# A change to a kernel

A Trainium2 kernel in Tile for eight cores. Each change is traced through the code before it is run; then its result is given, and at the end why.

## The inputs

From the reference program:

~~~python
D_MODEL = 1024
BATCH = 1
SEQ = 512
DEPTH = 2
GRID_W = 64
CTX_LEN = 256
HEAD_DIM = 64
MIX_W = D_MODEL
POOL_W = MIX_W // 4
POOL_WINDOWS = (2, 4, 8, 16)
POOL_GW = POOL_W // len(POOL_WINDOWS)
ATT_W = MIX_W // 2
ATT_HEADS = ATT_W // HEAD_DIM
ATT_KV_HEADS = max(1, ATT_HEADS // 4)
ATT_GROUP = ATT_HEADS // ATT_KV_HEADS
ATT_KV_W = ATT_KV_HEADS * HEAD_DIM
WINDOW = 128
ATT_BLOCK = 128
HG_VW = MIX_W - POOL_W - ATT_W
HG_HEADS = HG_VW // HEAD_DIM
HG_DK = HEAD_DIM
HG_DV = HEAD_DIM
HG_KW = HG_HEADS * HG_DK
HG_CHUNK = 64
IN_SIZES = (POOL_W, ATT_W, ATT_KV_W, ATT_KV_W, HG_KW, HG_KW, HG_KW, HG_VW, HG_VW)
IN_W = sum(IN_SIZES)
D_FF = 4 * D_MODEL
ROPE_BASE = 10000.0
EPS = 1e-6
NEG_BIG = -1e30
kernel_name = "hybrid_pool_swa_hgrn2_prefix_dit"
_drawn_inputs = setup_float32
def setup_float32(seed: int = 0) -> dict:
    key = jax.random.key(0)
    ks = jax.random.split(key, 20)
    nrm = lambda k, shape, s: jax.random.normal(k, shape, jnp.float32) * s
    return {
        'x': nrm(ks[0], (BATCH, SEQ, D_MODEL), 1.0),
        'c': nrm(ks[1], (BATCH, D_MODEL), 1.0),
        'ctx': nrm(ks[2], (BATCH, CTX_LEN, D_MODEL), 1.0),
        'c_ctx': nrm(ks[3], (D_MODEL,), 1.0),
        'w_ada': nrm(ks[4], (DEPTH, D_MODEL, 6 * D_MODEL), D_MODEL ** -0.5),
        'b_ada': nrm(ks[5], (DEPTH, 6 * D_MODEL), 0.02),
        'norm1_w': 1.0 + nrm(ks[6], (DEPTH, D_MODEL), 0.1),
        'w_in': nrm(ks[7], (DEPTH, D_MODEL, IN_W), D_MODEL ** -0.5),
        'pool_w': nrm(ks[8], (DEPTH, len(POOL_WINDOWS), POOL_GW, POOL_GW), POOL_GW ** -0.5),
        'pool_scale': 1.0 + nrm(ks[9], (DEPTH, POOL_W), 0.1),
        'attn_sink': nrm(ks[10], (DEPTH, ATT_HEADS), 0.5),
        'hg_lower': nrm(ks[11], (DEPTH, 2, HG_KW), 0.5),
        'hg_norm_w': 1.0 + nrm(ks[12], (DEPTH, HG_DV), 0.1),
        'w_out': nrm(ks[13], (DEPTH, MIX_W, D_MODEL), MIX_W ** -0.5),
        'norm2_w': 1.0 + nrm(ks[14], (DEPTH, D_MODEL), 0.1),
        'w_mlp1': nrm(ks[15], (DEPTH, D_MODEL, D_FF), D_MODEL ** -0.5),
        'w_mlp2': nrm(ks[16], (DEPTH, D_FF, D_MODEL), D_FF ** -0.5),
        'final_norm_w': 1.0 + nrm(ks[17], (D_MODEL,), 0.1),
    }
def setup_float32(seed=0):
    import zlib
    import numpy as np
    out = dict(_drawn_inputs(seed))
    spreads = {}
    factors = {'attn_sink': 8.0, 'hg_lower': 8.0}
    for name, (base, spread) in spreads.items():
        noise = np.random.default_rng([zlib.crc32(name.encode()), seed]).standard_normal(out[name].shape)
        drawn = base * np.exp(spread * noise) if base else spread * noise
        out[name] = __import__('jax').numpy.asarray(drawn.astype(out[name].dtype))
    for name, factor in factors.items():
        out[name] = (out[name] * factor).astype(out[name].dtype)
    return out
def setup_inputs():
    return {k: jnp.asarray(v).astype(jnp.bfloat16) for k, v in setup_float32(0).items()}
~~~

## The kernel

This version passes the check below. Parts that the changes do not touch are left out, as marked.

~~~python
from concourse import mybir, bass
import numpy as np
import ml_dtypes
AF = mybir.ActivationFunctionType
ALU = mybir.AluOpType
AX = mybir.AxisListType
BF = mybir.dt.bfloat16
F32 = mybir.dt.float32
U16 = mybir.dt.uint16
G8 = [list(range(8))]
ALL = ("core_a", "core_b", "hbm")
EPS = 1e-6
CH = 32
BIG = 1e36
def input_shard_spec():
    return {
        "x": (None, ALL, None),
        "ctx": (None, ALL, None),
        "w_ada": (None, None, ALL),
        "b_ada": (None, ALL),
        "w_mlp1": (None, None, ALL),
        "w_mlp2": (None, ALL, None),
        "attn_sink": (None, ALL),
        "hg_lower": (None, None, ("core_a", "core_b")),
        "pool_scale": (None, ALL),
    }
# ... lines 27 to 78 left out
def _mask_consts():
    s = np.arange(128)[:, None]
    t = np.arange(128)[None, :]
    same = s // CH == t // CH
    return np.stack([same & (s <= t), same & (s >= t)], 1).astype(np.uint16).reshape(128, 256)
# ... lines 84 to 99 left out
def kernel(tc, ins, outs):
    nc = tc.nc
    act, dve, pool_e, pe = nc.scalar, nc.vector, nc.gpsimd, nc.tensor
    pid = nc.sync.partition_id()
    track = {"on": False}
    class Seq:
        def __init__(self, eng, key):
            self.eng, self.key = eng, key
        def __getattr__(self, name):
            f = getattr(self.eng, name)
            def call(*a, **k):
                r = f(*a, **k)
                if track["on"]:
                    prev = track.get(self.key)
                    if prev is not None:
                        tc.add_manual_dep(r.ins, prev.ins.name, mybir.DependencyInfo(mybir.DependencyClass.NoSync, mybir.DependencyReason.SCHED_ONLY), reason="order")
                    track[self.key] = r
                return r
            return call
    act, dve, pe = Seq(nc.scalar, "act"), Seq(nc.vector, "dve"), Seq(nc.tensor, "pe")
    act.preload_act_table_set("natural_log_exp_and_others")
    with tc.sbuf_pool(name="sb", bufs=1) as sb, tc.psum_pool(name="ps", bufs=1) as ps:
        cnt = [0]
        inlayer = [None]
        def T(shape, dt=BF, name="t", tag=None, bufs=None):
            cnt[0] += 1
            if tag is None:
                if inlayer[0] is None:
                    tag = "%s_%d" % (name, cnt[0])
                else:
                    base = name if name != "t" else "%s_%s_%s" % (name, "x".join(map(str, shape)), "f" if dt == F32 else "b")
                    n = inlayer[0].get(base, 0)
                    inlayer[0][base] = n + 1
                    tag = "%s_%d" % (base, n)
            return sb.tile(shape, dt, name=tag if inlayer[0] is None else "%s_%d" % (name, cnt[0]), tag=tag, bufs=bufs)
        def P1():
            return ps.tile([128, 512], F32, name="p1", tag="p1", bufs=2)
        def PT1():
            return ps.tile([128, 512], F32, name="pt", tag="pt", bufs=1)
        def PJ():
            return ps.tile([128, 512], F32, name="pj", tag="pj", bufs=2)
        def P2():
            return ps.tile([128, 1024], F32, name="p2", tag="p2", bufs=1)
        junk = ps.tile([128, 512], F32, name="junk", tag="junk", bufs=1)
        def dep(a, b):
            tc.add_manual_dep(a.ins, b.ins.name, mybir.DependencyInfo(mybir.DependencyClass.Sync, mybir.DependencyReason.DATA), reason="paced")
        def fill(n):
            for _ in range(n):
                pe.matmul(junk[:], lhsT=ident, rhs=cb[:, 0:512], start=True, stop=True)
        def warm(n, after, src=None):
            if track["on"]:
                return
            with tc.high_priority(offset=-3000):
                for _ in range(n):
                    r = cb[:, 0:512] if src is None else src
                    m = pe.matmul(junk[:, 0:r.shape[1]], lhsT=ident, rhs=r, start=True, stop=True)
                    dep(m, after)
        gate_inst = [None]
        def ld(out, in_):
            i = nc.sync.dma_start(out=out, in_=in_)
            if gate_inst[0] is not None:
                dep(i, gate_inst[0])
        wada0 = T([128, 8, 768], name="wada", tag="wada")
        def ld_wada(w, l, j):
            ld(w[:, :, j * 256:(j + 1) * 256], ins["w_ada"][l, :, j * 256:(j + 1) * 256].rearrange("(k p) c -> p k c", p=128))
# ... lines 165 to 179 left out
        def C(n):
            return cb[:, off[n][0]:off[n][0] + off[n][1]]
# ... lines 182 to 186 left out
        VT = T([128, 44], F32)
        def load_ada1():
            w = T([128, 8, 768], name="wada", tag="wada")
            for j in range(3):
                ld_wada(w, 1, j)
            wada.append(w)
        Wqk, Wn, Wg, Wo, W1, W2 = [], [], [], [], [], []
        sinkT, plw, vecs_in = [], [], []
        def col(l, o, n):
            return ins["w_in"][l][:, bass.ds(o, n)].rearrange("(k p) c -> p k c", p=128)
        def load_qk(l):
            a = T([128, 8, 128], name="wqk", tag="wqk")
            ld(a[:, :, 0:64], col(l, pid * 64 + 256, 64))
            ld(a[:, :, 64:128], col(l, (pid // 4) * 64 + 768, 64))
            Wqk.append(a)
        def load_in(l):
            wi = ins["w_in"][l]
            if l == 1:
                load_qk(l)
            b = T([128, 8, 352], name="wn", tag="wn")
            for i, (o, n) in enumerate(((1024, 64), (1280, 64), (1536, 64))):
                ld(b[:, :, i * 64:(i + 1) * 64], col(l, (pid // 2) * 64 + o, 64))
            ld(b[:, :, 192:224], col(l, pid * 32 + 1792, 32))
            ld(b[:, :, 224:288], col(l, (pid // 4) * 64 + 896, 64))
            ld(b[:, :, 288:352], col(l, (pid // 2) * 64, 64))
            Wn.append(b)
        def load_g(l):
# ... lines 214 to 229 left out
            plw.append(pw)
        def prep(l, after):
            sc, h = vecs_in[l]
            f = sinkT[l][0]
            dep(dve.tensor_copy(f[0:32, 2:3], sc[:]), after)
            dep(dve.tensor_copy(f[:, 3:4], h[:]), after)
        def load_out(l):
            o = T([128, 8, 1024], name="wo", tag="wo")
            wo = ins["w_out"][l]
            ld(o[0:64], wo[256:768, :].rearrange("(r p) c -> p r c", p=64))
            ld(o[64:96], wo[768:1024, :].rearrange("(r p) c -> p r c", p=32))
            ld(o[96:128], wo[0:256, :].rearrange("(r p) c -> p r c", p=32))
            Wo.append(o)
        def load_mlp(l):
            a = T([128, 8, 512], name="w1", tag="w1")
            ld(a[:], ins["w_mlp1"][l].rearrange("(k p) c -> p k c", p=128))
            b = T([128, 4, 1024], name="w2", tag="w2")
            ld(b[:], ins["w_mlp2"][l].rearrange("(k p) c -> p k c", p=128))
            W1.append(a), W2.append(b)
# ... lines 249 to 255 left out
        def load_consts():
            ld(cb[:], cb_d[:, :])
            ld(cf[:], cf_d[:, :])
            ld(mk[:].rearrange("p a b -> p (a b)"), mk_d[:, :])
            ld(bd[:].rearrange("p a b -> p (a b)"), bd_d[bass.ds(pid // 2, 1), :, :].rearrange("g p f -> (g p) f"))
            ld(hl[:].rearrange("p a b c -> p (a b c)"), ins["hg_lower"][:, :, :].rearrange("a b c -> (a b c)")[None, :].to_broadcast([128, 256]))
        load_qk(0)
        ld_wada(wada0, 0, 2)
        AT = T([128, 2, 6, 128], name="AT")
# ... lines 265 to 273 left out
        with tc.collective(replica_groups=G8, shared_outs=shared, sems=28) as cc:
            sems = list(cc.sems)
            def bcast(dst, src, **kw):
                s = sems.pop()
                inc = cc.remote_dma_broadcast_einops(dst, src, remote_sem=s, **kw)
                return lambda: cc.wait_inc(s, inc, acquire=[dst])
            def AG(dst, src):
                return bcast(dst, src, repeat="R p f -> S p R f")
            def AGT2(dst, src):
                ws = [bcast(dst[:, 4 * i:4 * i + 4].rearrange("p k (r t) -> p k r t", r=8), src[:, 4 * i:4 * i + 4], repeat="R p k t -> S p k R t") for i in range(2)]
                return lambda: [w() for w in ws]
            def AGT(dst, src):
                return bcast(dst[:].rearrange("p k (r t) -> p k r t", r=8), src[:], repeat="R p k t -> S p k R t")
            def sigm(r, z, tmp):
                act.activation(tmp, z, AF.Exp, scale=-1.0)
                act.activation(tmp, tmp, AF.Ln, bias=1.0)
                act.activation(r, tmp, AF.Exp, scale=-1.0)
# ... lines 291 to 293 left out
            def silu_c():
                vp = P1()
                pe.matmul(vp[:, 0:16], lhsT=Vc[:], rhs=ident[0:16, 0:16], start=True, stop=True)
                dve.tensor_scalar(cz[:], vp[:, 0:16], -43.0, None, ALU.max)
                sigm(ct[:], cz[:], ct[:])
                dve.tensor_tensor(sil[:].rearrange("p a b -> p (a b)"), cz[:], ct[:], ALU.mult)
            def vecs():
                vp = P1()
                pe.matmul(vp[:, 0:44], lhsT=Vn[:], rhs=ident[0:44, 0:44], start=True, stop=True)
                dve.tensor_copy(VT[:], vp[:, 0:44])
            bT = [VT[:, 0:6], VT[:, 6:12]]
            nw = [[VT[:, 12 + 8 * l:20 + 8 * l], VT[:, 28 + 8 * l:36 + 8 * l]] for l in range(2)]
            def ada_mm(l, p, js, after=None):
                for j in js:
                    for k in range(8):
                        m = pe.matmul(p[:, j * 2:(j + 1) * 2], lhsT=wada[l][:, k, j * 128:(j + 1) * 128], rhs=sil[:, :, k], start=(k == 0), stop=(k == 7))
                        if after is not None:
                            dep(m, after)
            def ada(l, p=None):
                if p is None:
                    p = P1()
                    ada_mm(l, p, range(6))
                m = T([128, 6, 2], name="mT")
                r = dve.tensor_tensor(m[:], p[:, 0:12].rearrange("p (j c) -> p j c", c=2), bT[l][:, :, None].to_broadcast([128, 6, 2]), ALU.add)
                w = AG(mallT[l][:], m[:].rearrange("p j c -> p (j c)"))
                return w, r
            def ada_post(l):
                m = mallT[l][:].rearrange("p r (j c) -> p (r j) c", c=2)
                r = {}
                for i in range(2):
                    A = T([128, 8, 2], F32)
                    B = T([128, 8, 2], F32)
                    dve.scalar_tensor_tensor(A[:], m[:, (3 * i + 1) * 8:(3 * i + 2) * 8, :], 1.0, nw[l][i][:, :, None].to_broadcast([128, 8, 2]), ALU.add, ALU.mult)
                    dve.tensor_copy(B[:], m[:, 3 * i * 8:(3 * i + 1) * 8, :])
                    r["A%d" % i], r["B%d" % i] = A, B
                return r
            def ada_gate(l, r, i, after=None):
                m = mallT[l][:].rearrange("p r (j c) -> p (r j) c", c=2)
                sec = m[:, (3 * i + 2) * 8:(3 * i + 3) * 8, :]
                gm = T([128, 8, 96], name="gm", tag="gm")
                pool_e.tensor_copy(gm[:, :, 0:64], sec[:, :, 0:1].to_broadcast([128, 8, 64]))
                pool_e.tensor_copy(gm[:, :, 64:96], sec[:, :, 1:2].to_broadcast([128, 8, 32]))
                g = T([96, 1024], name="gate", tag="gate%d" % (i * (1 + l)))
                for hf in range(2):
                    p = PJ()
                    for k in range(4):
                        m = pe.matmul(p[0:96, k * 128:(k + 1) * 128], lhsT=gm[:, hf * 4 + k, :], rhs=ident, start=True, stop=True)
                        if after is not None:
                            dep(m, after)
                    act.copy(g[:, hf * 512:(hf + 1) * 512], p[0:96])
                r["G%d" % i] = g
# ... lines 345 to 351 left out
            def diag_rstd(a, b):
                act.activation(st[a:b, 5:6], st[a:b, 4:5], AF.Ln, bias=epst[a:b])
                act.activation(st[a:b, 6:7], st[a:b, 5:6], AF.Exp, scale=-0.5)
                act.activation(dg[a:b, a:b], ident[a:b, a:b], AF.Identity, scale=st[a:b, 6:7])
            def rstd_fin(a, b, n=3):
                dve.reduce_sum(st[a:b, 4:5], st[a:b, 0:n], axis=AX.X)
                diag_rstd(a, b)
            def modL(dst, A, B):
                px, py = PJ(), PJ()
                h = T([128, 8, 64], name="hown")
                at = {0: (px, 0), 1: (px, 1), 4: (px, 2), 5: (px, 3), 2: (py, 0), 3: (py, 1), 6: (py, 2), 7: (py, 3)}
                for k in range(8):
                    t, o = at[k]
                    m = pe.matmul(t[:, o * 64:(o + 1) * 64], lhsT=xn[0:64, k * 128:(k + 1) * 128], rhs=dg[0:64, 0:64], start=True, stop=True)
                warm(6, m)
                ws = []
                for i in range(2):
                    for k in range(4 * i, 4 * i + 4):
                        t, o = at[k]
                        src = t[:, o * 64:(o + 1) * 64]
                        if t is px:
                            dve.tensor_scalar(h[:, k], src, A[:, k, 0:1], B[:, k, 0:1], ALU.mult, ALU.add)
                        else:
                            act.activation(h[:, k], src, AF.Identity, scale=A[:, k, 0:1], bias=B[:, k, 0:1])
                    ws.append(bcast(dst[:, 4 * i:4 * i + 4].rearrange("p k (r t) -> p k r t", r=8), h[:, 4 * i:4 * i + 4], repeat="R p k t -> S p k R t"))
                return h, lambda: [w() for w in ws]
            def modT(a, b, A, B, c, after=None):
# ... lines 379 to 381 left out
                for k in range(8):
                    m = pe.matmul(p[:, k * n:(k + 1) * n], lhsT=(xb if A is None else xn)[a:b, k * 128:(k + 1) * 128], rhs=dg[a:b, a:b], start=True, stop=True)
                    if after is not None:
                        dep(m, after)
# ... lines 386 to 395 left out
            CHK = ((0, 512), (512, 768), (768, 1024))
            def resid(p, a, b, G, last=False, chk=CHK, after=None):
                for i, (c0, c1) in enumerate(chk):
                    cs = slice(c0, c1)
                    ty = T([96, 512], F32, name="ty", tag="ty%d" % (i % 2))
                    tv = ty[a:b, 0:c1 - c0]
                    ti = dve.tensor_tensor(tv, p[i], G[a:b, cs], ALU.mult)
                    if after is not None:
                        dep(ti, after)
                    dve.tensor_tensor(xr[a:b, cs], xr[a:b, cs], tv, ALU.add)
                    if not last:
                        pool_e.tensor_copy(xn[a:b, cs], xr[a:b, cs])
                    act.activation(tv, xr[a:b, cs], AF.Square, scale=1.0 / 32, accum_out=st[a:b, i:i + 1])
# ... lines 409 to 424 left out
            mods = [ada_post(0), None]
            md = mods[0]
            wl()
            def modk(x, k, c):
                if k % 3 == 2 and c == 0:
                    return act.activation(x, x, AF.Identity, scale=md["A0"][:, k, c:c + 1], bias=md["B0"][:, k, c:c + 1])
                return dve.tensor_scalar(x, x, md["A0"][:, k, c:c + 1], md["B0"][:, k, c:c + 1], ALU.mult, ALU.add)
            for k in range(8):
                mi = modk(hTl[0][:, k, :], k, 0)
# ... lines 434 to 439 left out
            for k in range(8):
                mcs.append(modk(hTc[0][:, k, :], k, 1))
            own_l = T([128, 8, 64])
            own_c = T([128, 8, 32])
            for o, rw, c in ((own_l, raw_l, 0), (own_c, raw_c, 1)):
                n = 64 if c == 0 else 32
                pool_e.tensor_tensor(o[:], rw[:], md["A0"][:, :, c:c + 1].to_broadcast([128, 8, n]), ALU.mult)
                pool_e.tensor_tensor(o[:], o[:], md["B0"][:, :, c:c + 1].to_broadcast([128, 8, n]), ALU.add)
            def qk_lat(l):
                qkl = P1()
                for k in range(8):
                    mm = pe.matmul(qkl[:], lhsT=Wqk[l][:, k, :], rhs=hTl[0][:, k, :], start=(k == 0), stop=(k == 7))
                    if k == 0:
                        gate_inst[0] = mm
                sv, inlayer[0] = inlayer[0], None
                if l == 0:
                    load_out(0)
                load_mlp(l)
                if l == 0:
                    load_ada1()
                gate_inst[0] = None
                inlayer[0] = sv
                qb = T([128, 512], name="qb")
                qbi = act.copy(qb[:], qkl[:])
                rp = P1()
                pe.matmul(rp[:], lhsT=C("rot"), rhs=qb[:], start=True, stop=True)
                t1 = T([128, 512])
                t2 = T([128, 512])
                dve.tensor_tensor(t1[:], qb[:], C("cos"), ALU.mult)
                dve.tensor_tensor(t2[:], rp[:], C("sin"), ALU.mult)
                qT = T([64, 512], name="qT")
                kT = T([64, 512], name="kT")
                dve.tensor_tensor(qT[:], t1[0:64], t2[0:64], ALU.add)
                kTi = dve.tensor_tensor(kT[:], t1[64:128], t2[64:128], ALU.add)
                return qT, kT, kTi, mm
            def lower_bound(after):
                lb = T([128, 2, 64], F32, name="lb", tag="lb")
                oml = T([128, 2, 64], F32, name="oml", tag="oml")
                dep(dve.tensor_tensor(lb[:], hl[:, 1], hl[:, 0], ALU.subtract), after)
                dve.tensor_scalar(lb[:], lb[:], -43.0, None, ALU.max)
                sigm(lb[:], lb[:], oml[:])
                dve.tensor_scalar(oml[:], lb[:], -1.0, 1.0, ALU.mult, ALU.add)
                return lb, oml
            nextl = {}
            for l in range(2):
                inlayer[0] = nextl
                nextl = {}
                ctxq = l == 0
                nt = 96 if ctxq else 64
                md = mods[l]
                def gates(l=l, md=md, nt=nt, ctxq=ctxq):
                    gp = PJ()
                    for m in range(2):
                        for k in range(8):
                            pe.matmul(gp[:, m * 96:m * 96 + 64], lhsT=Wg[l][:, k, m * 128:(m + 1) * 128], rhs=own_l[:, k, :], start=(k == 0), stop=(k == 7))
                        if ctxq:
                            for k in range(8):
                                pe.matmul(gp[:, m * 96 + 64:m * 96 + 96], lhsT=Wg[l][:, k, m * 128:(m + 1) * 128], rhs=own_c[:, k, :], start=(k == 0), stop=(k == 7))
                    gz = T([128, 2, nt], F32, name="gz")
                    gr = T([128, 2, nt], F32, name="gr")
                    gs = T([128, 8, nt], name="gs")
                    dve.tensor_scalar(gz[:], gp[:, 0:192].rearrange("p (m t) -> p m t", m=2)[:, :, 0:nt], -43.0, None, ALU.max)
                    sigm(gr[:], gz[:], gr[:])
                    dve.scalar_tensor_tensor(gz[:], gz[:], sinkT[l][0][:, 3:4], gr[:], ALU.mult, ALU.mult)
                    for r in range(8):
                        q = (r % 4) * 32
                        pool_e.tensor_copy(gs[64:96, r, :], gz[q:q + 32, r // 4, :])
                    return gs
                if l == 1:
                    gs = gs_next
                HL, HC = hTl[0], hTc[0]
                qT, kT, kTi, qmm = qk_next if l == 1 else qk_lat(0)
                zc = T([128, 6, 192], F32, name="zc", tag="x8")
                nat = T([128, 6, 160], name="nat")
                def proj_tile(ti):
                    p = PJ()[:]
                    for k in range(8):
                        if ti < 2:
                            lh = HC[:, k, ti * 128:(ti + 1) * 128]
                        else:
                            lh = HL[:, k, (ti - 2) * 128:(ti - 1) * 128]
                        pe.matmul(p[:, 0:352], lhsT=lh, rhs=Wn[l][:, k, :], start=(k == 0), stop=(k == 7))
                    dve.tensor_scalar(zc[:, ti, :], p[:, 0:192], -43.0, None, ALU.max)
                    act.copy(nat[:, ti, :], p[:, 192:352])
                sg = T([128, 6, 192], F32, name="sg", tag="x4b")
                tmp = T([128, 6, 192], F32, name="tmp", tag="x4c")
                hq = T([128, 6, 64], name="hq")
                kk = T([128, 6, 128], name="kk")
                qt = T([128, 6, 2, 64], name="qt")
                kt = T([128, 6, 2, 64], name="kt")
                vb = T([128, 6, 4, 32], name="vb")
                ZT = T([128, 6, 2, 128], name="ZT")
                Hs = T([128, 48], F32, name="Hs")
                U = T([128, 32, 24], F32, name="U", tag="x2")
# ... lines 534 to 537 left out
                rslot = {0: 0, 1: 16, 2: 8}
                last_k = [None]
                def hg_group(g, mcs=()):
                    sl = slice(2 * g, 2 * g + 2)
                    nw = 2 if l == 0 or g == 0 else 0
                    act.activation(tmp[:, sl], zc[:, sl], AF.Exp, scale=-1.0)
                    act.activation(tmp[:, sl], tmp[:, sl], AF.Ln, bias=1.0)
# ... lines 545 to 548 left out
                        gsrc = tmp[:, sl, 64:192]
                    else:
                        fv = sg[:, sl, 64:192]
                        bc = lambda a: a[:].rearrange("p a b -> p (a b)")[:, None, :].to_broadcast([128, 2, 128])
                        dve.tensor_tensor(fv, fv, bc(oml), ALU.mult)
                        dve.tensor_tensor(fv, fv, bc(lb), ALU.add)
                        pool_e.tensor_scalar(kk[:, sl], fv, -1.0, 1.0, ALU.mult, ALU.add)
                        act.activation(gg[:, sl], fv, AF.Ln)
                        gsrc = gg[:, sl]
                    pool_e.tensor_tensor(vb[:, sl], nat[:, sl, None, 0:32].to_broadcast([128, 2, 4, 32]), C("vmask").rearrange("p (c v) -> p c v", c=4)[:, None, :, :].to_broadcast([128, 2, 4, 32]), ALU.mult)
                    yield
                    ep = P1()
                    epv = ep[:, 0:256].rearrange("p (d t c) -> p d t c", d=2, t=2)
                    for d in range(2):
                        pe.matmul(ep[:, d * 128:(d + 1) * 128], lhsT=cf[:, d * 128:(d + 1) * 128], rhs=gsrc[:, :, d * 64:(d + 1) * 64], start=True, stop=True)
                    for i in range(2):
                        pe.matmul(ep[:, 256 + i * 8:256 + (i + 1) * 8], lhsT=gsrc[:, i, :], rhs=cf[:, 256:264], start=True, stop=True)
                    yield
                    eq = T([128, 2, 2, 64], F32, name="eq", tag="eq", bufs=2)
                    ek = T([128, 2, 2, 64], F32, name="ek", tag="ek", bufs=2)
                    act.activation(ek[:], epv.rearrange("p d t c -> p t d c"), AF.Exp, scale=-gsgn)
                    act.activation(eq[:], epv.rearrange("p d t c -> p t d c"), AF.Exp, scale=gsgn)
                    ki = dve.scalar_tensor_tensor(kt[:, sl].rearrange("p t d c -> p (t d c)"), ek[:].rearrange("p t d c -> p (t d c)"), BIG, kk[:, sl].rearrange("p t c -> p (t c)"), ALU.min, ALU.mult)
                    warm(nw, ki)
                    last_k[0] = ki
                    dv = [ki]
                    for d in range(2):
                        dv.append(dve.scalar_tensor_tensor(qt[:, sl, d, :], eq[:, :, d, :], BIG, hq[:, sl, :], ALU.min, ALU.mult))
                    rs_ = rslot[g]
                    dv.append(dve.tensor_copy(Hs[0:64, 16 * g:16 * g + 16], ep[0:64, 256:272]))
                    dve.tensor_copy(Hs[64:128, 2 * rs_:2 * rs_ + 16], ep[64:128, 256:272][:, ::-1])
                    if mcs:
                        for d in dv:
                            dep(d, mcs[7])
                    yield
                    up = P1()
                    for i in range(2):
                        pe.matmul(up[:, i * 128:(i + 1) * 128], lhsT=kt[:, 2 * g + i].rearrange("p d c -> p (d c)"), rhs=vb[:, 2 * g + i].rearrange("p c v -> p (c v)"), start=True, stop=True)
                    inner = ctxq or g > 0
                    if inner:
                        zp = PJ()
                        for i in range(2):
                            pe.matmul(zp[:, i * 256:i * 256 + 128], lhsT=qt[:, 2 * g + i].rearrange("p d c -> p (d c)"), rhs=ident, start=True, stop=True)
                            pe.matmul(zp[:, i * 256 + 128:i * 256 + 256], lhsT=kt[:, 2 * g + i].rearrange("p d c -> p (d c)"), rhs=ident, start=True, stop=True)
                    yield
                    uv = up[:, 0:256].rearrange("p (c v) -> p v c", v=32)
                    act.copy(U[0:64, :, 8 * g:8 * g + 8], uv[0:64])
                    act.copy(U[64:128, :, rs_:rs_ + 8], uv[64:128][:, :, ::-1])
                    if inner:
                        act.copy(ZT[:, sl].rearrange("p t a b -> p (t a b)"), zp[:])
                        yield
                        aps = [PJ(), P1()]
                        for i in range(2):
                            for d in range(2):
                                r = slice(d * 64, d * 64 + 64)
                                pe.matmul(aps[d][:, i * 128:(i + 1) * 128], lhsT=ZT[r, 2 * g + i, 1, :], rhs=ZT[r, 2 * g + i, 0, :], start=True, stop=True)
                        yield
                        for d in range(2):
                            dve.copy_predicated(AT[:, d, sl], mk[:, None, d, :].to_broadcast([128, 2, 128]), aps[d][:, 0:256].rearrange("p (t s) -> p t s", t=2))
                def qk_ctx():
                    qkc = PT1()
                    for k in range(8):
                        pe.matmul(qkc[:, 0:256], lhsT=Wqk[l][:, k, :], rhs=HC[:, k, :], start=(k == 0), stop=(k == 7))
                    kcT = T([64, 256], name="kcT")
                    dve.tensor_copy(kcT[:], qkc[64:128, 0:256])
                    qcT = None
                    if ctxq:
                        qcT = T([64, 256], name="qcT")
                        dve.tensor_scalar(qcT[:], qkc[0:64, 0:256], 0.125, None, ALU.mult)
                    return kcT, qcT
                msrc = T([128, 8, nt], name="msrc")
                hm = T([128, 8], F32)
                last_av = [None]
                sinkf, sinkb = sinkT[l]
                def att(i, qsrc, blocks, dst):
                    n = len(blocks)
                    w_ = n * 128
                    sp = P2() if n > 2 else PJ()
                    for j, (ka, m, va) in enumerate(blocks):
                        o = sp[:, j * 128:(j + 1) * 128]
                        pe.matmul(o, lhsT=qsrc, rhs=ka, start=True, stop=m is None)
                        if m is not None:
                            pe.matmul(o, lhsT=ident, rhs=m, start=False, stop=True)
                    pe.matmul(sp[:, w_:w_ + 1], lhsT=C("avg"), rhs=sinkb[:], start=True, stop=True)
                    yield
                    dve.reduce_max(hm[:, i:i + 1], sp[:, 0:w_ + 1], axis=AX.X, negate=True)
                    den = T([128, 2], F32)
                    PW = T([128, 648], name="PW", tag="PW", bufs=3)
                    PT_ = T([128, 640], name="PT", tag="PT", bufs=2)
                    act.activation(PW[:, 0:w_ + 1], sp[:, 0:w_ + 1], AF.Exp, bias=hm[:, i:i + 1], accum_out=den[:, 0:1])
                    yield
                    dve.reciprocal(den[:, 1:2], den[:, 0:1])
                    dve.tensor_scalar(PW[:, 0:w_], PW[:, 0:w_], den[:, 1:2], None, ALU.mult)
                    yield
                    tp = PT1() if n > 2 else sp
                    tb = tp[:, 0:n * 64].bitcast(BF)
                    for j in range(n):
                        pe.transpose(tb[:, j * 128:(j + 1) * 128], PW[:, j * 128:(j + 1) * 128], ident)
                    yield
                    if i in (1, 2, 3, 5):
                        act.copy(PT_[:, 0:w_], tb[:, 0:w_])
                    else:
                        dve.tensor_copy(PT_[:, 0:w_], tb[:, 0:w_])
                    yield
                    for j, (ka, m, va) in enumerate(blocks):
                        vm = pe.matmul(tp[0:64, 384:512], lhsT=va, rhs=PT_[:, j * 128:(j + 1) * 128], start=(j == 0), stop=(j == n - 1))
                    last_av[0] = vm
                    yield
                    dve.tensor_copy(dst, tp[0:64, 384:512].rearrange("p (s t) -> p s t", t=dst.shape[2]))
                def att_lat(t):
                    bl = list(cblk)
                    if t > 0:
                        bl.append((kT[:, (t - 1) * 128:t * 128], C("mprev"), nat[:, 2 + t - 1, 32:96]))
                    bl.append((kT[:, t * 128:(t + 1) * 128], None, nat[:, 2 + t, 32:96]))
                    if t < 3:
                        bl.append((kT[:, (t + 1) * 128:(t + 2) * 128], C("mnext"), nat[:, 2 + t + 1, 32:96]))
                    return att(t, qT[:, t * 128:(t + 1) * 128], bl, msrc[0:64, 2 * t:2 * t + 2, 0:64])
                def att_ctx(t):
                    return att(4 + t, qcT[:, t * 128:(t + 1) * 128], cblk, msrc[0:64, 4 * t:4 * t + 4, 64:96])
                def hg_out(tiles, cs):
                    op = P1()
                    for n, ti in enumerate(tiles):
                        o = op[0:32, n * 128:(n + 1) * 128]
                        va = nat[:, ti, 0:32]
                        pe.matmul(o, lhsT=va, rhs=AT[:, 0, ti, :], start=True, stop=False)
                        pe.matmul(o, lhsT=va, rhs=AT[:, 1, ti, :], start=False, stop=False)
                        for c in range(4):
                            pe.matmul(op[0:32, n * 128 + c * 32:n * 128 + (c + 1) * 32], lhsT=ST[:, ti * 4 + c, :], rhs=ZT[:, ti, 0, c * 32:(c + 1) * 32], start=False, stop=(c == 3))
                    yield
                    act.copy(msrc[64:96, :, cs], op[0:32, 0:len(tiles) * 128].rearrange("p (s t) -> p s t", s=8))
                def pool_mix(tiles, cs):
                    dp = P1()
                    last = len(tiles) - 1
                    N = len(tiles) * 128
                    for n, ti in enumerate(tiles):
                        o = dp[0:64, n * 128:(n + 1) * 128]
                        dk = 1 if n == 0 else (2 if n == last else 0)
                        seq = [(ti, dk)]
                        if n > 0:
                            seq.append((ti - 1, 3))
                        if n < last:
                            seq.append((ti + 1, 4))
                        for i, (s, k) in enumerate(seq):
                            pe.matmul(o, lhsT=nat[:, s, 96:160], rhs=bd[:, k, :], start=(i == 0), stop=(i == len(seq) - 1))
                    dT = T([64, N])
                    act.copy(dT[:], dp[0:64, 0:N])
                    yield
                    yp = P1()
                    pe.matmul(yp[0:32, 0:N], lhsT=plw[l][:], rhs=dT[:], start=True, stop=True)
                    yield
                    dve.tensor_scalar(msrc[96:128, :, cs], yp[0:32, 0:N].rearrange("p (s t) -> p s t", s=8), sinkf[0:32, 2:3], None, ALU.mult)
                if l == 1:
                    wc = ctx_in(qmm)
                for ti in range(2, 6):
                    proj_tile(ti)
                h = [hg_group(0), hg_group(1, () if l else mcs), hg_group(2)]
                for _ in range(3):
                    next(h[1])
                next(h[2])
                if l == 1:
                    wc()
                track.update(on=True, act=None, dve=None, pe=None)
                kcT, qcT = qk_ctx()
                cblk = [(kcT[:, j * 128:(j + 1) * 128], None, nat[:, j, 32:96]) for j in range(2)]
                run = {"h%d" % i: h[i] for i in range(3)}
                run.update({"a%d" % t: att_lat(t) for t in range(4)})
                run["o"] = hg_out(range(2, 6), slice(0, 64))
                run["m"] = pool_mix(range(2, 6), slice(0, 64))
                if ctxq:
                    run.update({"c%d" % t: att_ctx(t) for t in range(2)})
                    run["u"] = hg_out(range(2), slice(64, 96))
                    run["n"] = pool_mix(range(2), slice(64, 96))
                order = (
                    "p0 a0 a0 h2 p1 a0 a0 h2 a0 a1 h1 a1 a0 h0 f2 h0 a0 h1 a1 a2 "
                    "f2 h0 a1 a2 h0 h0 a1 h1 F h2 a2 a1 h1 h2 a1 a3 f2 a2 a2 a3 "
                    "S h2 a2 g c0 a2 h2 a3 T a3 c0 a3 o f2 a3 o a3 m c0 c1 "
                    "c0 c1 c0 c1 c0 m c1 c0 m c1 h0 c1 h0 c1 u n u n n x0 "
                    "x1 "
                    if l == 0 else
                    "p0 a0 a0 h2 p1 a0 a0 h2 a0 a1 h1 a1 a0 h0 f2 h0 a0 h1 a1 a2 "
                    "f2 h0 a1 a2 h0 h0 a1 h1 F h2 a2 a1 h1 h2 a1 a3 f2 a2 a2 a3 "
                    "S h2 a2 f2 a2 h2 a3 T a3 f2 a3 m o a3 o m a3 m x0 "
                )
                for tok in order.split():
                    if tok in run:
                        next(run[tok], None)
                    elif tok[0] == "f":
                        fill(int(tok[1:]))
                    elif tok[0] == "p":
                        proj_tile(int(tok[1:]))
                    elif tok == "g":
                        track["on"] = False
                        prep(l, last_k[0])
                        gs = gates()
                        track["on"] = True
                    elif tok[0] == "x":
                        track["on"] = False
                        ada_gate(l, md, int(tok[1:]), last_av[0])
                        track["on"] = True
                    elif tok == "F":
                        Fs = T([128, 24], F32)
                        pool_e.memset(Fs[:], -1e4 * gsgn)
                        dve.tensor_tensor(Fs[:, 0:23], Hs[:, 1:47:2], Hs[:, 2:48:2], ALU.add)
                        FF = T([128, 32, 24], F32, name="FF", tag="x4")
                        act.activation(FF[:], Fs[:, None, :].to_broadcast([128, 32, 24]), AF.Exp, scale=gsgn)
                    elif tok == "S":
                        S0 = T([128, 32, 24])
                        dve.tensor_tensor_scan(S0[:].rearrange("p v c -> p (v c)"), U[:].rearrange("p v c -> p (v c)"), FF[:].rearrange("p v c -> p (v c)"), 0.0, ALU.add, ALU.mult)
                    elif tok == "T":
                        ST = T([128, 24, 32])
                        pool_e.memset(ST[:, 0:8], 0.0)
                        dve.tensor_copy(ST[0:64, 1:24].rearrange("p c v -> p v c"), S0[0:64, :, 0:23])
                        pool_e.tensor_copy(ST[64:128, 0:7].rearrange("p c v -> p v c"), S0[64:128, :, 0:7][:, :, ::-1])
                        dve.tensor_copy(ST[64:128, 8:24].rearrange("p c v -> p v c"), S0[64:128, :, 7:23][:, :, ::-1])
                for gen in run.values():
                    assert next(gen, 0) == 0
                track["on"] = False
                wm = bcast(mix[l][:], msrc[:], rearrange="R P S F -> S P R F")
                if l == 0:
                    sv, inlayer[0] = inlayer[0], None
                    load_in(1)
                    load_g(1)
                    inlayer[0] = sv
                wm()
                if l == 1:
                    fnw = T([64, 1024], name="fnw", tag="x4")
                    ld(fnw[:], ins["final_norm_w"][:][None, :].to_broadcast([64, 1024]))
                MX = mix[l]
                h8 = slice(64, 96)
                sq = T([128, 8, nt], name="sq", tag="x4c")
                warm(3, dve.tensor_tensor(sq[h8], MX[h8], MX[h8], ALU.mult))
                mp = P1()
                sqv = sq[h8].rearrange("p (h e) t -> p h e t", e=2)
                for e in range(2):
                    pe.matmul(mp[h8, 0:4 * nt], lhsT=C("ones64")[h8], rhs=sqv[:, :, e, :], start=(e == 0), stop=(e == 1))
                rs = T([128, 4, nt], F32, name="rs")
                act.activation(rs[h8], mp[h8, 0:4 * nt].rearrange("p (h t) -> p h t", h=4), AF.Ln, bias=epst[h8])
                rb = T([128, 4, nt], name="rb")
                warm(2, act.activation(rb[h8], rs[h8], AF.Exp, scale=-0.5))
                g4 = gs[h8].rearrange("p (h e) t -> p h e t", e=2)
                mg = T([128, 8, nt], name="mg")
                dve.tensor_tensor(mg[h8], MX[h8], gs[h8], ALU.mult)
                dve.tensor_tensor(MX[h8].rearrange("p (h e) t -> p h e t", e=2), mg[h8].rearrange("p (h e) t -> p h e t", e=2), rb[h8, :, None, :].to_broadcast([32, 4, 2, nt]), ALU.mult)
                yp = []
                for (c0, c1), pt_ in zip(CHK, (P1(), P1(), PT1())):
                    yp.append(pt_[0:nt, 0:c1 - c0])
                    for r in range(8):
                        last_wo = pe.matmul(yp[-1], lhsT=MX[:, r, :], rhs=Wo[l][:, r, c0:c1], start=(r == 0), stop=(r == 7))
                warm(8, last_wo)
                if l == 1:
                    ada_gate(l, md, 1, last_wo)
                resid(yp, 0, nt, md["G0"])
                rstd_fin(0, nt)
                own2, wl = modL(hTl[1], md["A1"], md["B1"])
                if ctxq:
                    own2c = modT(64, 96, md["A1"], md["B1"], 1)
                    wc = AGT(hTc[1], own2c)
                    ap1 = PT1()
                    ada_mm(1, ap1, range(6), last_wo)
                    w, _ = ada(1, ap1)
                    w()
                    mods[1] = ada_post(1)
                def mlp1(H, n, nsl):
                    N = 8 * n
                    hid = T([128, 4, nsl, 8, 16], name="hid", tag="x4b" if nsl == 4 else "hidc")
                    pts = [P1(), P1(), PJ(), PJ()] if nsl == 4 else None
                    if nsl == 4:
                        for kh in range(2):
                            for ft in range(4):
                                if kh == 1 and ft == 3:
                                    gate_mm[0] = mm
                                for k in range(4 * kh, 4 * kh + 4):
                                    mm = pe.matmul(pts[ft][:], lhsT=W1[l][:, k, ft * 128:(ft + 1) * 128], rhs=H[:, k, :], start=(k == 0), stop=(k == 7))
# ... lines 822 to 825 left out
                    for ft in range(4):
                        if nsl == 4:
                            p = pts[ft][:]
                        else:
                            p = PJ()[:, 0:N]
                            for k in range(8):
                                pe.matmul(p, lhsT=W1[l][:, k, ft * 128:(ft + 1) * 128], rhs=H[:, k, :], start=(k == 0), stop=(k == 7))
# ... lines 833 to 837 left out
                def mlp2(hid, nsl, dst):
                    src = T([128, nsl, 1024], name="rssrc", tag="x8" if nsl == 4 else "x4")
                    ws = []
                    for t in range(nsl):
                        pp = P2() if nsl == 2 else None
                        for hf in range(2):
                            p = (PJ() if hf else P1())[:] if nsl == 4 else pp[:, hf * 512:(hf + 1) * 512]
                            for ft in range(4):
                                pe.matmul(p, lhsT=hid[:, ft, t].rearrange("p r a -> p (r a)"), rhs=W2[l][:, ft, hf * 512:(hf + 1) * 512], start=(ft == 0), stop=(ft == 3))
# ... lines 847 to 854 left out
                    return ws
                def rs_add(ws, dst, a, b, G, last=False, after=None):
                    n = b - a
                    chk = CHK if a == 0 else ((0, 512), (512, 1024))
                    if a == 0:
                        pts = [P1(), P1(), PT1()]
                        p = [pt_[a:b, 0:c1 - c0] for (c0, c1), pt_ in zip(CHK, pts)]
                    else:
                        p2 = P2()
                        p = [p2[a:b, c0:c1] for c0, c1 in chk]
                    for t in range(len(ws)):
                        ws[t]()
                        so = off["sel"][0] + t * 64
                        for i, (c0, c1) in enumerate(chk):
                            pe.matmul(p[i], lhsT=cb[:, so:so + n], rhs=dst[:, t, c0:c1], start=(t == 0), stop=(t == len(ws) - 1))
                    resid(p, a, b, G, last, chk, after)
                    rstd_fin(a, b, len(chk))
                wl()
                hid = mlp1(hTl[1], 64, 4)
                ws = mlp2(hid, 4, rsl[l])
                if ctxq:
                    wc()
                    hidc = mlp1(hTc[1], 32, 2)
                    rs_add(ws, rsl[l], 0, 64, md["G1"])
                    m1 = mods[1]
                    own_l, wl = modL(hTl[0], m1["A0"], m1["B0"])
                    wsc = mlp2(hidc, 2, rsc)
                    prep(1, gate_mm[0])
                    lbs = lower_bound(gate_mm[0])
                    sv, inlayer[0] = inlayer[0], nextl
                    gs_next = gates(1, m1, 64, False)
                    wl()
                    qk_next = qk_lat(1)
                    inlayer[0] = sv
                    def ctx_in(after, rs_add=rs_add, wsc=wsc, G=md["G1"], m1=m1):
                        rs_add(wsc, rsc, 64, 96, G, False, after)
                        own_c = modT(64, 96, m1["A0"], m1["B0"], 1, after)
                        return AGT(hTc[0], own_c)
                else:
                    rs_add(ws, rsl[l], 0, 64, md["G1"], True)
            inlayer[0] = None
            fo = T([128, 512], name="fo")
            for i in range(2):
                cs = slice(i * 512, (i + 1) * 512)
                hsl = slice(i * 64, (i + 1) * 64)
                dve.scalar_tensor_tensor(fo[hsl], xr[0:64, cs], st[0:64, 6:7], fnw[:, cs], ALU.mult, ALU.mult)
                wf = AG(fin[hsl], fo[hsl])
                wf()
                nc.sync.dma_start(out=outs[0][0][:, cs].rearrange("(r p) c -> p r c", p=64), in_=fin[hsl])
~~~

## The check

Each version is built for the chip and then run in the instruction-level simulator with its race detector on. The run must end, and the outputs must be finite and agree with the reference within bounds. A version can fail by a data race, a semaphore race, a deadlock, NaN or inf, wrong values, a read of memory that it has not written, or a refusal by the build. The simulator fills memory that was never written with NaN and refuses most reads of bytes that still belong to an earlier tile. Tile gives a tile its slot at its first write; tiles of one tag take their slots in the order in which the code first writes them, while other ready work may be reordered; a deadlock over slots is found when the kernel is built.

## Change 1, to the kernel above

~~~diff
--- before.py
+++ after.py
@@ -487,14 +487,16 @@
                 ctxq = l == 0
                 nt = 96 if ctxq else 64
                 md = mods[l]
-                def gates(l=l, md=md, nt=nt, ctxq=ctxq):
-                    gp = PJ()
+                gsl = [None]
+                def gates(l=l, md=md, nt=nt, ctxq=ctxq, own_l=own_l):
+                    gp = P2() if ctxq else PJ()
                     for m in range(2):
                         for k in range(8):
                             pe.matmul(gp[:, m * 96:m * 96 + 64], lhsT=Wg[l][:, k, m * 128:(m + 1) * 128], rhs=own_l[:, k, :], start=(k == 0), stop=(k == 7))
                         if ctxq:
                             for k in range(8):
                                 pe.matmul(gp[:, m * 96 + 64:m * 96 + 96], lhsT=Wg[l][:, k, m * 128:(m + 1) * 128], rhs=own_c[:, k, :], start=(k == 0), stop=(k == 7))
+                    yield
                     gz = T([128, 2, nt], F32, name="gz")
                     gr = T([128, 2, nt], F32, name="gr")
                     gs = T([128, 8, nt], name="gs")
@@ -504,7 +506,7 @@
                     for r in range(8):
                         q = (r % 4) * 32
                         pool_e.tensor_copy(gs[64:96, r, :], gz[q:q + 32, r // 4, :])
-                    return gs
+                    gsl[0] = gs
                 if l == 1:
                     gs = gs_next
                 HL, HC = hTl[0], hTc[0]
@@ -568,6 +570,7 @@
                     ek = T([128, 2, 2, 64], F32, name="ek", tag="ek", bufs=2)
                     act.activation(ek[:], epv.rearrange("p d t c -> p t d c"), AF.Exp, scale=-gsgn)
                     act.activation(eq[:], epv.rearrange("p d t c -> p t d c"), AF.Exp, scale=gsgn)
+                    yield
                     ki = dve.scalar_tensor_tensor(kt[:, sl].rearrange("p t d c -> p (t d c)"), ek[:].rearrange("p t d c -> p (t d c)"), BIG, kk[:, sl].rearrange("p t c -> p (t c)"), ALU.min, ALU.mult)
                     warm(nw, ki)
                     last_k[0] = ki
@@ -584,17 +587,23 @@
                     up = P1()
                     for i in range(2):
                         pe.matmul(up[:, i * 128:(i + 1) * 128], lhsT=kt[:, 2 * g + i].rearrange("p d c -> p (d c)"), rhs=vb[:, 2 * g + i].rearrange("p c v -> p (c v)"), start=True, stop=True)
-                    inner = ctxq or g > 0
-                    if inner:
+                    def zmm():
                         zp = PJ()
                         for i in range(2):
                             pe.matmul(zp[:, i * 256:i * 256 + 128], lhsT=qt[:, 2 * g + i].rearrange("p d c -> p (d c)"), rhs=ident, start=True, stop=True)
                             pe.matmul(zp[:, i * 256 + 128:i * 256 + 256], lhsT=kt[:, 2 * g + i].rearrange("p d c -> p (d c)"), rhs=ident, start=True, stop=True)
+                        return zp
+                    if g > 0:
+                        zp = zmm()
                     yield
                     uv = up[:, 0:256].rearrange("p (c v) -> p v c", v=32)
                     act.copy(U[0:64, :, 8 * g:8 * g + 8], uv[0:64])
                     act.copy(U[64:128, :, rs_:rs_ + 8], uv[64:128][:, :, ::-1])
-                    if inner:
+                    if ctxq or g > 0:
+                        if g == 0:
+                            yield
+                            zp = zmm()
+                        yield
                         act.copy(ZT[:, sl].rearrange("p t a b -> p (t a b)"), zp[:])
                         yield
                         aps = [PJ(), P1()]
@@ -645,7 +654,7 @@
                     for j in range(n):
                         pe.transpose(tb[:, j * 128:(j + 1) * 128], PW[:, j * 128:(j + 1) * 128], ident)
                     yield
-                    if i in (1, 2, 3, 5):
+                    if i in (1, 3, 5):
                         act.copy(PT_[:, 0:w_], tb[:, 0:w_])
                     else:
                         dve.tensor_copy(PT_[:, 0:w_], tb[:, 0:w_])
@@ -702,7 +711,7 @@
                 for ti in range(2, 6):
                     proj_tile(ti)
                 h = [hg_group(0), hg_group(1, () if l else mcs), hg_group(2)]
-                for _ in range(3):
+                for _ in range(4):
                     next(h[1])
                 next(h[2])
                 if l == 1:
@@ -718,16 +727,19 @@
                     run.update({"c%d" % t: att_ctx(t) for t in range(2)})
                     run["u"] = hg_out(range(2), slice(64, 96))
                     run["n"] = pool_mix(range(2), slice(64, 96))
+                    prep(l, last_k[0])
+                    run["g"] = gates()
                 order = (
-                    "p0 a0 a0 h2 p1 a0 a0 h2 a0 a1 h1 a1 a0 h0 f2 h0 a0 h1 a1 a2 "
-                    "f2 h0 a1 a2 h0 h0 a1 h1 F h2 a2 a1 h1 h2 a1 a3 f2 a2 a2 a3 "
-                    "S h2 a2 g c0 a2 h2 a3 T a3 c0 a3 o f2 a3 o a3 m c0 c1 "
-                    "c0 c1 c0 c1 c0 m c1 c0 m c1 h0 c1 h0 c1 u n u n n x0 "
-                    "x1 "
+                    "p0 a0 a0 h2 h2 a0 h2 p1 a0 a1 a0 h0 h1 a1 a0 h0 f1 a0 a1 h0 "
+                    "h1 h0 h1 a2 c0 a1 h0 h0 h1 a2 h1 a1 c0 a2 h2 a3 a1 f1 a1 a2 "
+                    "h2 F a3 c0 a2 S h2 c0 c0 a2 g c0 h2 a3 a2 a3 a3 T c0 c1 "
+                    "h2 m m a3 c1 o o a3 h0 c1 m c1 c1 g h0 c1 h0 h0 c1 u "
+                    "u n n n x0 "
                     if l == 0 else
-                    "p0 a0 a0 h2 p1 a0 a0 h2 a0 a1 h1 a1 a0 h0 f2 h0 a0 h1 a1 a2 "
-                    "f2 h0 a1 a2 h0 h0 a1 h1 F h2 a2 a1 h1 h2 a1 a3 f2 a2 a2 a3 "
-                    "S h2 a2 f2 a2 h2 a3 T a3 f2 a3 m o a3 o m a3 m x0 "
+                    "p0 a0 a0 h2 h2 a0 h2 p1 a0 a1 a0 h0 h1 a1 a0 f2 h0 a0 a1 h0 "
+                    "h1 h0 h1 a2 f1 a1 h0 h0 h1 a2 h1 a1 a2 h2 a3 a1 f1 a1 a2 h2 "
+                    "F a3 a2 S h2 a2 f2 h2 a3 a2 a3 a3 T h2 m m a3 o o a3 "
+                    "m x0 "
                 )
                 for tok in order.split():
                     if tok in run:
@@ -736,11 +748,6 @@
                         fill(int(tok[1:]))
                     elif tok[0] == "p":
                         proj_tile(int(tok[1:]))
-                    elif tok == "g":
-                        track["on"] = False
-                        prep(l, last_k[0])
-                        gs = gates()
-                        track["on"] = True
                     elif tok[0] == "x":
                         track["on"] = False
                         ada_gate(l, md, int(tok[1:]), last_av[0])
@@ -763,6 +770,8 @@
                 for gen in run.values():
                     assert next(gen, 0) == 0
                 track["on"] = False
+                if l == 0:
+                    gs = gsl[0]
                 wm = bcast(mix[l][:], msrc[:], rearrange="R P S F -> S P R F")
                 if l == 0:
                     sv, inlayer[0] = inlayer[0], None
@@ -795,8 +804,7 @@
                     for r in range(8):
                         last_wo = pe.matmul(yp[-1], lhsT=MX[:, r, :], rhs=Wo[l][:, r, c0:c1], start=(r == 0), stop=(r == 7))
                 warm(8, last_wo)
-                if l == 1:
-                    ada_gate(l, md, 1, last_wo)
+                ada_gate(l, md, 1, last_wo)
                 resid(yp, 0, nt, md["G0"])
                 rstd_fin(0, nt)
                 own2, wl = modL(hTl[1], md["A1"], md["B1"])
@@ -882,7 +890,9 @@
                     prep(1, gate_mm[0])
                     lbs = lower_bound(gate_mm[0])
                     sv, inlayer[0] = inlayer[0], nextl
-                    gs_next = gates(1, m1, 64, False)
+                    for _ in gates(1, m1, 64, False, own_l):
+                        pass
+                    gs_next = gsl[0]
                     wl()
                     qk_next = qk_lat(1)
                     inlayer[0] = sv
~~~

### Trace

1. Hunks in diff order.
   - `gates` becomes a generator with a `yield` after its matmuls. `gp` moves from tag pj to p2 when `ctxq`, `own_l` is bound as a default, and the result goes to `gsl[0]`.
   - `hg_group` gains a `yield` between the two Exp activations and `ki`, so eq, ek and ep (p1) stay live over one more step.
   - `zmm()` wraps the `zp` matmuls (pj). Group 0 calls it after the U copies, and one more `yield` comes before the ZT copy.
   - The PT_ copy for i=2 moves from act to dve.
   - The head start of `h[1]` becomes 4 nexts.
   - `prep` and `run["g"]` move ahead of the order, with tracking on.
   - Both order strings are new, and the `g` and `x1` handling is dropped.
   - `gs = gsl[0]` is set at l=0; `ada_gate(l, md, 1, last_wo)` now runs in both layers; the layer-1 gates are exhausted by a `for`.

2. Do the step counts fit `assert next(gen, 0) == 0`? The printed yields of `hg_group` give, for g>0: s1 (preparation), s2 ep, s3 eq/ek, s4 ki and Hs, s5 up and zp, s6 U, s7 ZT, s8 aps, s9 AT. Group 0 in layer 0 has s5 up, s6 U, s7 zp, s8 ZT, s9 aps, s10 AT; in layer 1 it ends at s6. Some inner lines of s1 are left out, but its closing `yield` is printed.
   - Layer 0: h1 has 4 steps done and 5 tokens; h2 has 1 and 8; h0 has 10 tokens. Each of a0..a3, c0 and c1 has 7 tokens for the 7 steps of `att`. o and u have 2, m and n have 3, g has 2.
   - Layer 1: h0 has 6 tokens, h1 5, h2 8, each a 7, o 2, m 3.
   Every generator is exhausted, so the assert holds.

3. Tag p2 has one slot. Does `gp` collide with an `att` tile? In layer 0 a P2 is held from step 1 of an `a` to step 2, where `reduce_max` and the Exp read it. The order gives a0(1) a0(2), a1(1) a1(2), a2(1) a2(2), a3(1) a3(2), without overlap. The first `g` follows a3(2) and the second comes near the end. Between them only c tokens start scores, and those have n=2, so `sp = P2() if n > 2 else PJ()` takes pj. In layer 1 the starts also alternate. No second P2 is wanted while one is live.

4. Tag p1 has two slots; ep now lives s2 to s4. Layer 0, live counts:
   - h2 s2 makes 1, h2 s4 makes 0.
   - h1 s5 (up) makes 1, h0 s2 makes 2; `h1` s6 frees up, h0 s4 frees ep.
   - h0 s5 then s6: 1, 0. h1 s8 then s9: 1, 0. h2 s5 then s6: 1, 0.
   - h2 s8 makes 1, s9 makes 0; m's second step makes yp, 1; o makes 2 and its second step 1; m's third step 0.
   - h0 s9, s10: 1, 0; then u and n one at a time.
   The peak is 2. Layer 1 gives the same peak: up1 with ep0, later yp with op. A third live tile never arises, so no matmul waits for a reader that the forced engine order places behind it.

5. Tag pj has two slots, and a c generator holds one from step 1 to step 7 because `tp = PT1() if n > 2 else sp`. Layer 0:
   - zp1 is made at h1 s5 and freed at s7, then c0(1) makes 1.
   - h1 s8 adds aps, 2; s9 leaves 1.
   - h2 s5 adds zp2, 2; s7 leaves 1.
   - h2 s8 adds aps, 2; c0(7) leaves 1; c1(1) makes 2; h2 s9 leaves 1.
   - h0 s7 adds zp0, 2; s8 leaves 1; h0 s9 adds aps, 2; s10 leaves 1; c1(7) leaves 0.
   - x0 then uses two in turn.
   p0 and p1 run while pj is empty. With `gp` in pj, c0, the h2 aps and gp would make three after the first g; P2 avoids that. Layer 1 has no c and stays lower.

6. Tag pt has one slot, held from step 4 to step 7 of an `a`. a1(4) follows a0(7), a2(4) follows a1(7), a3(4) follows a2(7), in both strings. PW has 3 slots: at most two are live (a2 with c0, then c0 with a3). PT_ has 2: a2 and c0 are both live once, then freed at a2(6) and c0(6) before a3(5). eq and ek have 2 slots each; h2 reaches s4 before h0 reaches s3, so one is in use.

7. Is any data read before its writer? h0 s1 follows p1. F needs Hs from every group's s4: h0, h1 and h2 have passed it. S needs U from every s6: h2's s6 token stands immediately before F in both strings. o follows T, h1 s9 and h2 s9; u follows h0 s10. a0(6) reads `nat` of the context tiles after p1. The uses of AT, ZT and ST therefore follow their writes in program order, and Tile derives the semaphores from that.

8. `prep(l, last_k[0])` before the order: is `last_k[0]` set? It is assigned after the new yield; `for _ in range(4)` carries h[1] through it, so it is the ki of group 1 and not None. With tracking on, the copies follow qk_ctx's copies on dve, after ki, so `dep` agrees with the queue. load_g is left out; nothing between the old and the new place of `prep` loads vectors. sinkf columns 2 and 3 are thus written before the last m step and the second g step.

9. Names in `gates`. `own_l=own_l` binds the layer-0 tile, and own_c at function level is still the layer-0 tile, since ctx_in's is local. For layer 1 the call passes the modL result. The `gsl` cell is rebound only at the next iteration, after `gs_next = gsl[0]`. `gs = gsl[0]` at l=0 follows the second g token. The tags gz_0, gr_0, gs_0 are reused across layers as before; the layer-0 gs was last read in the MX scaling, ahead in the code.

10. PSUM bits in `gp`: the four groups share one bank, and per the Trainium skill's PSUM page a starting matmul clears the bank's bits and leaves the data. They run one after another, each finished before the next starts, and tracking fixes their order on the tensor engine. dve reads columns 0:192 after all four.

11. `ada_gate(..., 1, last_wo)` at l=0: its two PJ tiles come after the order has emptied pj, while yp holds p1, p1 and pt. G1 goes to tag gate1, G0 to gate0, layer 1's second to gate2, so none waits for another. md["G1"] is set before `rs_add` and ctx_in's default read it. The removed x1 carried only a pacing dependency on last_av; `last_wo` replaces it.

12. The dve copy at i=2 reads bf16 PSUM into SBUF, which the skill's PSUM page allows for VectorE at any dtype. The pool copies in `gates` still touch SBUF only.

13. Weighing: no place yields a fault. The riskiest new access is `gp` in the single p2 slot, held across many tokens; a3(2) before the first g and the n=2 choice of PJ for c0 and c1 close it. Next come the p1 and pj counts, which touch but never exceed two. What remains is the left-out part of `hg_group`. The version is expected to pass.

Verdict before the run: it passes the check (chance of passing: 88 in 100).

### Result

The version passed the check.

## Why change 1 passed

A near version deadlocked:

~~~text
concourse.bass_interp.DeadlockException: Deadlock detected!
Tile t_203_1734 (needed by I-1735, InstMemset from kernel.py::766) is waiting for a slot of tag 't_128x24x32_b_0' of pool 'sb' (bufs=1); all of that tag's slots are held by t_97_701.
Tile wg_855 (needed by I-856, InstDMACopy from kernel.py::159) is waiting for a slot of tag 'wg' (without tag= or offset=, a tile's tag is its name) of pool 'sb' (bufs=1); all of that tag's slots are held by wg_253.
Tile gm_120_920 (needed by I-921, InstTensorCopy from kernel.py::334) is waiting for a slot of tag 'gm' of pool 'sb' (bufs=1); all of that tag's slots are held by gm_106_828.
[cut]
~~~

From that version to this one:

~~~diff
--- before.py
+++ after.py
@@ -732,12 +732,12 @@
                 order = (
                     "p0 a0 a0 h2 h2 a0 h2 p1 a0 a1 a0 h0 h1 a1 a0 h0 f1 a0 a1 h0 "
-                    "h1 h0 h1 a2 c0 a1 h0 h0 h1 a2 h1 a1 c0 a2 h2 a3 a1 f1 a2 h2 "
-                    "F a3 c0 a2 a1 S h2 c0 c0 a2 g c0 h2 a3 a3 a3 T a2 c0 c1 "
+                    "h1 h0 h1 a2 c0 a1 h0 h0 h1 a2 h1 a1 c0 a2 h2 a3 a1 f1 a1 a2 "
+                    "h2 F a3 c0 a2 S h2 c0 c0 a2 g c0 h2 a3 a2 a3 a3 T c0 c1 "
                     "h2 m m a3 c1 o o a3 h0 c1 m c1 c1 g h0 c1 h0 h0 c1 u "
                     "u n n n x0 "
                     if l == 0 else
                     "p0 a0 a0 h2 h2 a0 h2 p1 a0 a1 a0 h0 h1 a1 a0 f2 h0 a0 a1 h0 "
-                    "h1 h0 h1 a2 f1 a1 h0 h0 h1 a2 h1 a1 a2 h2 a3 a1 f1 a2 h2 F "
-                    "a3 a2 a1 S h2 a2 f2 h2 a3 a3 a3 T a2 h2 m m a3 o o a3 "
+                    "h1 h0 h1 a2 f1 a1 h0 h0 h1 a2 h1 a1 a2 h2 a3 a1 f1 a1 a2 h2 "
+                    "F a3 a2 S h2 a2 f2 h2 a3 a2 a3 a3 T h2 m m a3 o o a3 "
                     "m x0 "
                 )
~~~

The easiest break was tag `pt`, built with `bufs=1`. An `att` for a latent tile takes that slot at its fourth step (`tp = PT1() if n > 2 else sp`) and gives it up only after its seventh, the DVE copy to `dst`. In this version `a1 f1 a1 a2` puts a1(7) ahead of a2(4), and `a3 a2 a3 a3` puts a2(7) ahead of a3(4), in both strings.

The near version differs only there. It has a2(4) at `a1 f1 a2`, then a2(5), and only then a1(7). The transposes of a2(4) need the slot that a1(7) frees. Since `if i in (1, 3, 5)` sends i=2 to `dve`, a2(5) is a DVE copy that needs those transposes, and `Seq` orders a1(7) behind it. That is a cycle of slot and engine order.

The message as printed, which is cut, names neither `pt` nor these copies. Its lines wait on tags `t_128x24x32_b_0`, `wg` and `gm`, and are likely consequences: layer 0 never finishes, so its tiles are never released. The near version's other inversion, a3(4) before a2(7), closes no such loop by itself, because a3(5) goes to `act` (not run). The deciding rules are in the code: one slot and a forced order.

On a chip. No chip run of this version is shown, and a pass in the simulator leaves that open.

The trace in hindsight. The forecast was right. Step 6 decided it: "a2(4) follows a1(7)" and "a3(4) follows a2(7)" recount correctly in both strings, though step 13 ranks `gp` in p2 as riskiest instead. Step 11 is false in "so none waits for another": the tag is `"gate%d" % (i * (1 + l))`, so G0 of both layers is gate0, and layer 1's waits for layer 0's, last read in an earlier `resid`. It also passes over the single `gm` slot. The token counts of steps 2 to 5 recount. Step 8 rests partly on the left-out `load_g`, and step 2 on unseen lines of `hg_group`. The pass settles the slot doubts of steps 3 to 6 and 11 for the build.

To carry over. When a change reorders interleaved generators under a forced per-engine order, check for each single-slot tag that the last reader of the old tile comes, on its own engine, before any instruction that depends on the next tile's first write.
